# A change to a kernel

A Trainium2 kernel in raw Bass. Each change is traced through the code before it is run; then its result is given, and at the end why.

## The inputs

From the reference program:

~~~python
D_MODEL = 1024
BATCH = 1
SEQ = 128
DEPTH = 2
DEC_BATCH = 1
DEC_SEQ = 512
PAST_LEN = 128
GRID_W = 64
N_EVEN = (DEPTH + 1) // 2
N_ODD = DEPTH // 2
NORM_EPS = 1e-6
GDN_HEADS = 4
GDN_DK = 128
GDN_DV = 128
GDN_CONV_W = 5
GDN_CHUNK = 64
HY_CH = 512
HY_ORDER = 2
HY_CONV_W = 3
HY_EMB = 33
HY_BANDS = (HY_EMB - 1) // 2
HY_FILTER_HIDDEN = 64
HY_DECAY_TARGET = 1e-2
HY_SHORT_DECAY_PCT = 0.3
HY_LONG_DECAY_PCT = 1.5
GQA_HEADS = 4
GQA_KV_HEADS = 2
GQA_HEAD_DIM = 128
MLA_HEADS = 4
MLA_Q_RANK = 256
MLA_KV_RANK = 128
MLA_NOPE_DIM = 128
MLA_ROPE_DIM = 64
MLA_V_DIM = 128
ROPE_THETA = 10000.0
Q_BLOCK = 128
GDN_QK_W = GDN_HEADS * GDN_DK
GDN_W = GDN_HEADS * GDN_DV
EVEN_SPLITS = (GDN_QK_W, GDN_QK_W, GDN_W, 2 * GDN_HEADS, 2 * GDN_HEADS, GDN_W, HY_CH, HY_CH, HY_CH, HY_CH)
EVEN_IN = sum(EVEN_SPLITS)
EVEN_MIX = GDN_W + HY_CH
GQA_W = GQA_HEADS * GQA_HEAD_DIM
GQA_KV_W = GQA_KV_HEADS * GQA_HEAD_DIM
MLA_W = MLA_HEADS * MLA_V_DIM
ODD_IN = sum(ODD_SPLITS)
~~~

The reference program's inputs, by name, type and shape:

~~~text
x_prompt: float32 [1, 128, 1024]
x_sample: float32 [1, 512, 1024]
state_gdn_fwd: float32 [1, 1, 4, 128, 128]
state_gdn_bwd: float32 [1, 1, 4, 128, 128]
cache_gqa_k: float32 [1, 1, 128, 2, 128]
cache_gqa_v: float32 [1, 1, 128, 2, 128]
cache_mla_ckv: float32 [1, 1, 128, 128]
cache_mla_kpe: float32 [1, 1, 128, 64]
c: float32 [1, 1024]
c_ctx: float32 [1024]
mod_w: float32 [2, 1024, 3072]
mod_b: float32 [2, 3072]
pre_norm_g: float32 [2, 1024]
post_norm_g: float32 [2, 1024]
even_in_w: float32 [1, 1024, 4112]
gdn_conv_w: float32 [1, 5, 1536]
gdn_a_log: float32 [1, 2, 4]
gdn_dt_bias: float32 [1, 2, 4]
gdn_norm_g: float32 [1, 128]
hyena_conv_w: float32 [1, 3, 1536]
hyena_conv_b: float32 [1, 1536]
hyena_ffn_w1: float32 [1, 33, 64]
hyena_ffn_b1: float32 [1, 64]
hyena_ffn_w2: float32 [1, 64, 64]
hyena_ffn_b2: float32 [1, 64]
hyena_ffn_w3: float32 [1, 64, 2048]
hyena_sin_freq: float32 [1, 2, 64]
hyena_bias: float32 [1, 2, 512]
even_out_w: float32 [1, 1024, 1024]
odd_in_w: float32 [1, 1024, 2496]
gqa_q_norm_g: float32 [1, 128]
gqa_k_norm_g: float32 [1, 128]
mla_q_norm_g: float32 [1, 256]
mla_q_up: float32 [1, 256, 768]
mla_kv_norm_g: float32 [1, 128]
mla_kv_up: float32 [1, 128, 1024]
odd_out_w: float32 [1, 1024, 1024]
~~~

## The kernel

This version passes the check below. Parts that the changes do not touch are left out, as marked.

~~~python
import math
from contextlib import ExitStack
import numpy as np
import concourse.bass as bass
from concourse import mybir
F32 = mybir.dt.float32
I32 = mybir.dt.int32
ALU = mybir.AluOpType
ACT = mybir.ActivationFunctionType
AXX = mybir.AxisListType.X
P = 128
D = 1024
KD = D // P
LS, LP = 512, 128
NT = (LS + LP) // P
TS = LS // P
TP = TS
TOK = LS + LP
H = 4
# ... lines 20 to 24 left out
RQ, RKV, ROPE = 256, 128, 64
WC = 256
WSLOTS = 3
ZPAD = TOK + 8
CMW = TOK + 4
CMP = LS + 4
BASE = 16
LEVELS = [16, 32, 64]
# ... lines 33 to 44 left out
FILLS = [("film", 2), ("vectors", 2), ("film2", 2), ("filt0", 2 * NT), row((0, 0)), ("filt1", 2 * NT),
# ... lines 46 to 69 left out
def fill_starts(fills):
    start, at = {}, 0
    for name, n in fills:
        start[name] = at
        at += n
# ... lines 75 to 79 left out
def unit_fills(at):
# ... lines 81 to 84 left out
    for kind, u in order:
        n = {"s": 5, "t": 5, "p": 1}[kind] if UNITS[u][0] == "sample" else 1
        table[u] = dict(table[u] or {}, **{kind: at})
        at += n
        if kind == "p" and u in GATE_UNITS:
            table[u]["g"] = at
            at += 2
    return table
def inverse_fills(start):
# ... lines 94 to 97 left out
    for n, tiles in enumerate(GROUPS):
        groups.append({"tiles": tiles, "chains": [(t, d) for t in tiles for d in range(2)], "T1": start[f"inv{n}"],
                       "levels": [start[f"inv{n}_{l}"] for l in range(len(LEVELS))]})
# ... lines 101 to 103 left out
def constants():
# ... lines 105 to 119 left out
    half = np.arange(P) + 0.5
    ang = 2 * np.pi * ((times[:, None] * half[None, :]) % (2 * n)) / (2 * n)
# ... lines 122 to 125 left out
    for name, n in (("", LS), ("_p", LP)):
        order = times if n == LS else np.arange(n)
        if n == LP:
            ang = 2 * np.pi * ((np.arange(n)[:, None] * half[None, :]) % (2 * n)) / (2 * n)
# ... lines 130 to 132 left out
        tt = np.linspace(0.0, 1.0, n, dtype=f32)[:, None]
# ... lines 134 to 141 left out
    for width in (128, ROPE):
        r = width // 2
        half = r // 2
        inv = (10000.0 ** (-np.arange(half, dtype=f32) * 2.0 / r)).astype(f32)
# ... lines 146 to 153 left out
def program(nc, a, out, consts):
    start = fill_starts(FILLS)
    ctx = ExitStack()
    with ctx:
        def sb(name, shape, dt=F32):
            return ctx.enter_context(nc.sbuf_tensor(name, shape, dt))
        def sem(name):
            return ctx.enter_context(nc.semaphore(name))
        ps = ctx.enter_context(nc.psum_tensor("ps", [P, BANKS, 512], F32))
        ctx.enter_context(nc.allow_non_contiguous_dma("small parameter vectors"))
        hT = sb("hT", [P, KD, TOK])
        mix = sb("mix", [P, 8, TOK])
# ... lines 166 to 169 left out
        one = sb("one", [P, 1])
        ones = one[:, :].broadcast_to([P, P])
# ... lines 172 to 189 left out
        def view(at, *shape):
            n = int(np.prod(shape))
            v = phase[:, at:at + n]
# ... lines 193 to 212 left out
        w3 = mflat[:, 2560:2560 + 2048].rearrange("p (o s c) -> p o s c", o=2, s=2)
        pos_rows, skip_rows = view(18944, TOK), view(19584, 1024)
        rows = view(26120, 256)
        abw, ab_parts = view(26120, KD, 32), view(26640, TOK)
        film_w = view(26376, 264)
        h2, turns, turns_f = view(26640, TOK), view(27280, TOK), view(27920, TOK)
# ... lines 219 to 224 left out
        qT, kT = view(7680, H, TOK), view(10240, H, TOK)
# ... lines 226 to 245 left out
        base = [[pflat[:, at:at + BASE * n].rearrange("p (h c) -> p h c", h=n) for at in (192, 192 + BASE * n)]
                for n in TH]
        bases = [pflat[:, 192:192 + 2 * BASE * n].rearrange("p (h c) -> p h c", h=2 * n) for n in TH]
        part = [[pflat[:, at:at + BASE * n].rearrange("p (h c) -> p h c", h=n) for at in (576, 768)] for n in TH]
# ... lines 250 to 254 left out
        rr, vn, S, Sp = dec[0], dec[1], gm0[0], gm0[1]
# ... lines 256 to 264 left out
        oq, ok = view(13056, H, TOK), view(15616, 2, TOK + P)
        mqT, ckvT = view(17152, 2, TOK), view(18432, TOK + P)
        qnT, qpT = view(19200, H, TOK), view(21760, H, TOK)
        qpe, knT = view(24320, NT, WC), view(25600, H, TOK + P)
        vm, kpT = hflat[:, 0:3072].rearrange("p (t n) -> p t n", t=NT + 1), hflat[:, 3072:3072 + TOK + P]
# ... lines 270 to 281 left out
        film_col = sem("film_col")
# ... lines 283 to 285 left out
        tap_in = sem("tap_in")
# ... lines 287 to 291 left out
        ab_in = sem("ab_in")
        state_in = sem("state_in")
        odd_in = sem("odd_in")
        stored = sem("stored")
# ... lines 296 to 301 stand in the diff
        taps_ready = sem("taps_ready")
        scond_ready = sem("scond_ready")
        cond_zero = sem("cond_zero")
        mod_ready = sem("mod_ready")
# ... lines 306 to 327 left out
        U1_ready = sem("U1_ready")
# ... lines 329 to 362 left out
        last_U = [g["levels"][-1] + 2 * len(g["chains"]) - 1 for g in inv_groups]
        def bank(f):
            return ps[:, f % BANKS, :]
        def wait_full(eng, f):
            eng.wait_ge(bank_full[f % BANKS], f // BANKS + 1)
        def wait_free(eng, f):
            if f >= BANKS:
                eng.wait_ge(bank_free[f % BANKS], f // BANKS)
        def wait_drained(eng, f):
            eng.wait_ge(bank_free[f % BANKS], f // BANKS + 1)
        def full(f):
            return bank_full[f % BANKS]
        def free(f):
            return bank_free[f % BANKS]
# ... lines 377 to 380 left out
        def toks(t):
            return slice(t * P, t * P + P)
        def cols(t):
            return slice(t * P, t * P + P) if t < TS else slice(CMP, CMP + P)
        def halves(ap, b):
            return ap.rearrange("p (h n two b) -> p h n two b", h=H, two=2, b=b)
        def chunk_list():
# ... lines 388 to 394 left out
            columns = [c0 + WC * half for c0 in (HV0, HX10, HX20) for half in range(2)]
# ... lines 396 to 399 left out
            for half, f in enumerate(hy_gates):
                lst.append((even, HG0 + WC * half, WC, f + 2))
# ... lines 402 to 409 left out
            for n, c0 in enumerate((GQ0, GQ0 + WC, GK0, GK0 + WC, MQ0, MQ0 + WC)):
                lst.append((odd, c0, WC if n < 5 else RKV + ROPE, in_f[n][NT - 1]))
                if n < len(LAST):
                    lst.append(modulation_chunk(LAST[n]))
            for j, c0 in enumerate((GG0, GG0 + WC, MG0, MG0 + WC)):
                lst.append((odd, c0, WC, start["in_g"] + 3 * j + 2))
# ... lines 416 to 425 left out
        for _, _, _, last in chunks[len(EARLY):z1_at - 4]:
# ... lines 427 to 431 left out
        slot_of += [2, 1, 0, 1, WSLOTS - 1, WSLOTS - 1]
        slot_of += range(WSLOTS + 1)
        slot_of += [i % WSLOTS for i in range(len(chunks) - len(slot_of))]
# ... lines 435 to 445 stand in the diff
            def load_chunk(i):
                w, c0, n, last = chunks[i]
                if last == out_f[0][4 * (NT - 1)]:
                    wait_full(sp, last_U[-1])
                earlier = [n_ for n_ in range(i) if slot_of[n_] == slot_of[i]]
                if earlier:
# ... lines 452 to 461 stand in the diff
            load_chunk(0)
            sp.dma_start(dft, consts["k_dft"].rearrange("(t p) n -> p t n", p=P)).then_inc(dft_in, 16)
            sp.dma_start(dneg, consts["k_dneg"]).then_inc(dft_in, 16)
            sp.dma_start(dft_p, consts["k_dft_p"]).then_inc(dft_in, 16)
            load_chunk(1)
            load_chunk(2)
            sp.dma_start(x[:, 0:TS, :], a["x_sample"][0].rearrange("(t p) d -> p t d", p=P)).then_inc(x_in, 16)
            sp.dma_start(x[:, TP, :], a["x_prompt"][0]).then_inc(x_in, 16)
            for i in range(3, len(chunks)):
                load_chunk(i)
            for t in range(NT):
                sp.wait_ge(x_ready, NT + t + 1)
                dst = out["y_sample"][0, toks(t), :] if t < TS else out["y_prompt"][0]
                sp.dma_start(dst, x[:, t, :]).then_inc(y_stored, 16)
            sp.wait_ge(y_stored, 16 * NT)
        @block.gpsimd
        def _(pool):
            steps = [0]
            def chained(ins):
                steps[0] += 1
                ins.then_inc(pool_step, 1)
                pool.wait_ge(pool_step, steps[0])
            nc.gpsimd.memset(one[:, :], 1.0).then_inc(const_ok, 1)
            nc.gpsimd.memset(eps[:, 0:1], EPS).then_inc(const_ok, 1)
            nc.gpsimd.memset(eps[:, 1:2], EPS * P).then_inc(const_ok, 1)
# ... lines 487 to 493 left out
            pool.dma_start(r2[0:60, :], a["gdn_conv_w"].rearrange("l j (r c) -> (l j r) c", c=P)).then_inc(rows_in, 16)
            pool.dma_start(r2[60:96, :], a["hyena_conv_w"].rearrange("l j (r c) -> (l j r) c", c=P))\
                .then_inc(rows_in, 16)
# ... lines 497 to 515 stand in the diff
                    .then_inc(ready, 1)
            for t in range(NT):
                pool.wait_ge(sq_ready, t + 1)
                inverse_roots(stat[:, 1, t:t + 1], stat[:, 0, t:t + 1], D, rstd_ready)
# ... lines 520 to 539 left out
            for t in range(NT):
                for d in range(2):
                    pool.wait_ge(expd, 2 * t + d + 1)
                    m_incl = masks[:, 2 * d * P:2 * d * P + P].unsqueeze(1).broadcast_to([P, H, P])
# ... lines 544 to 550 left out
            pool.wait_ge(U1_ready, 2 * NT)
            def root_heads(n):
                pool.wait_ge(oss_ready, n + 1)
                st = slice(4 * NORM_ORDER[n], 4 * NORM_ORDER[n] + 4)
                inverse_roots(stat[:, 1, st], stat[:, 0, st], P, orstd_ready)
            for i, s in enumerate(SCAN[:-1]):
                for d in range(2):
# ... lines 558 to 560 left out
                    nc.gpsimd.tensor_tensor(kd[:, d, :].rearrange("p (h c) -> p h c", h=H),
                                            k_tm[:, t, :].rearrange("p (h c) -> p h c", h=H),
                                            gsm[:, KDF, t, 4 * d:4 * d + 4].unsqueeze(2).broadcast_to([P, H, P]),
                                            ALU.mult).then_inc(kd_ready, 1)
                if i == 0:
                    wait_full(pool, last_U[-1])
                    pool.wait_ge(acol_ready, 3)
                    for n in range(2 * KD):
                        nc.gpsimd.tensor_tensor(diag0[:, n, :], ident[:, :],
                                                gcol_l[0][:, n % KD, n // KD:n // KD + 1].broadcast_to([P, P]),
# ... lines 571 to 573 left out
                if i == 1:
                    wait_drained(pool, scan_fill(start, 0, 7))
                    for n, nm in enumerate(("new_gdn_fwd", "new_gdn_bwd")):
                        pool.dma_start(out[nm][0, 0].rearrange("h k v -> k h v"),
# ... lines 578 to 592 left out
            for n, nm in enumerate(("gqa_q_norm_g", "gqa_k_norm_g", "mla_kv_norm_g")):
                pool.dma_start(g_rows[:, n, :], a[nm].broadcast_to([P, P])).then_inc(odd_in, 16)
# ... lines 595 to 614 left out
            for n in range(2 * KD):
                if n == KD:
                    wait_full(pool, units[GATE_UNITS[0]]["g"] + 1)
                nc.gpsimd.tensor_tensor(diag1[:, n % KD, :], ident[:, :],
                                        gcol_l[1][:, n % KD, n // KD:n // KD + 1].broadcast_to([P, P]),
# ... lines 620 to 624 left out
        def _(act):
            steps = [0]
            def chained(ins):
                steps[0] += 1
                ins.then_inc(act_step, 1)
                act.wait_ge(act_step, steps[0])
# ... lines 631 to 639 left out
                nc.scalar.activation(sqs_l[layer], x[:, t, :], ACT.Square, accum_out=stat[:, 0, t:t + 1])\
                    .then_inc(sq_ready, 1)
            act.dma_start(pos_rows[0:33, 0:LS], consts["k_pos"]).then_inc(film_in, 16)
# ... lines 643 to 654 stand in the diff
            def take_modulation_rows(which):
                for group in (EARLY, LATE):
                    if which in group[2:]:
                        wait_full(act, col_f[group[group.index(which) - 2]])
# ... lines 659 to 664 stand in the diff
            nc.scalar.activation(vec1[:, :], bank(f)[:, 0:99], ACT.Copy).then_inc(free(f), 1)
            wait_full(act, f + 1)
            nc.scalar.activation(vec2[:, :], bank(f + 1)[:, 0:108], ACT.Copy).then_inc(free(f + 1), 1)
            wait_drained(act, f + 1)
# ... lines 669 to 674 stand in the diff
            def take_even(f, dst):
                wait_full(act, f)
                nc.scalar.activation(dst, bank(f), ACT.Copy).then_inc(free(f), 1)
            def scale_x(t):
                act.wait_ge(rstd_ready, t + 1)
                nc.scalar.activation(x[:, t, :], x[:, t, :], ACT.Copy, scale=stat[:, 1, t:t + 1])\
# ... lines 681 to 704 left out
            def modulate_x(layer, places):
                for n in places:
# ... lines 707 to 711 left out
                    for k in range(4):
                        c = 0 if t < TS else 1
                        ins = nc.scalar.activation(hT[:, k, toks(t)], bank(f)[:, k * P:k * P + P],
                                                   ACT.Identity, bias=modc_l[layer][:, k, c:c + 1],
                                                   scale=acol_l[layer][:, k, c:c + 1])
                    ins.then_inc(free(f), 1)
            modulate_x(0, range(NT))
            def take_gates(f, m0):
# ... lines 720 to 723 left out
                nc.scalar.activation(mix[:, m0:m0 + 2, LS:TOK],
# ... lines 725 to 746 left out
            for n in range(5):
                take_rows(hy_rows[n], n, LATE[2 * n:2 * n + 2])
                if n == 0:
                    for g, at in enumerate((slice(0, LS), slice(LS, TOK))):
                        f = start["ab"] + g
                        wait_full(act, f)
                        nc.scalar.activation(ab_parts[:, at], bank(f)[:, 0:at.stop - at.start], ACT.Copy)\
# ... lines 754 to 766 left out
            nc.scalar.activation(gsm[:, T1, :, :], gsm[:, T1, :, :], ACT.Ln, bias=1.0)
            nc.scalar.activation(alog, alog, ACT.Exp)
            nc.scalar.activation(gsm[:, BE, :, :], ab[:, :, 8:16], ACT.Exp, scale=-1.0).then_inc(g_act, 1)
# ... lines 770 to 773 left out
            def take_decays(t):
                for d in range(2):
# ... lines 776 to 779 left out
                    for h in range(H):
                        ins = nc.scalar.activation(dec[t % 2][:, d, h * P:h * P + P], bank(f)[:, h * P:h * P + P],
                                                   ACT.Relu, bias=gsm[:, CS, t, 4 * d + h:4 * d + h + 1], scale=-1.0)
                    ins.then_inc(free(f), 1)
                    wait_drained(act, f)
                    nc.scalar.activation(dec[t % 2][:, d, :], dec[t % 2][:, d, :], ACT.Exp, scale=-1.0)\
# ... lines 786 to 801 left out
            act.wait_ge(const_ok, 3)
            chained(nc.scalar.activation(stat[:, 1, :], stat[:, 0, :], ACT.Ln, scale=float(P), bias=eps[:, 1:2]))
            chained(nc.scalar.activation(gsm[:, T3, :, 0:4], gsm[:, T3, :, 0:4], ACT.Ln, bias=eps[:, 0:1]))
            nc.scalar.activation(stat[:, 1, :], stat[:, 1, :], ACT.Exp, scale=-0.5)
            nc.scalar.activation(gsm[:, T3, :, 0:4], gsm[:, T3, :, 0:4], ACT.Exp, scale=-0.5).then_inc(rinv_ready, 1)
# ... lines 807 to 818 left out
            take_turned(start["tr_v"], v_tm)
            for n, g in enumerate(inv_groups):
                chains, nch = g["chains"], len(g["chains"])
                for m, (t, d) in enumerate(chains):
# ... lines 823 to 828 stand in the diff
                        wait_full(act, f)
                        nc.scalar.activation(Uinv[:, 2 * t + d, :], bank(f), ACT.Copy).then_inc(free(f), 1)
                for m, (t, d) in enumerate(chains):
                    f = g["levels"][-1] + nch + m
                    wait_full(act, f)
                    rows_d = slice(64 * d, 64 * d + 64)
                    nc.scalar.activation(halves(Uinv[rows_d, 2 * t + d, :], 64)[:, :, 0, 1 - d, :],
                                         bank(f)[rows_d, 0:256].rearrange("p (h c) -> p h c", h=H), ACT.Copy)\
# ... lines 837 to 846 stand in the diff
                wait_drained(act, scan_fill(start, step, 9))
                if n >= 2:
                    act.wait_ge(oss_ready, n - 1)
# ... lines 850 to 908 left out
            nc.scalar.activation(ostat[:, 1, :, :], ostat[:, 1, :, :], ACT.Exp, scale=-0.5).then_inc(oinv_ready, 1)
            for j in range(4):
                take_gates(start["in_g"] + 3 * j, 2 * j)
            for t in range(NT + 1):
                f = start["tr_att"] + 3 * t
                if t < NT:
# ... lines 915 to 918 left out
                    for k in range(2):
                        ins = nc.scalar.activation(mqT[:, k, toks(t)], bank(f)[:, (2 + k) * P:(3 + k) * P], ACT.Copy,
                                                   scale=vec1[:, 97 + k:98 + k])
# ... lines 922 to 933 left out
            for n, dst in ((0, qnT),):
# ... lines 935 to 940 left out
                nc.scalar.activation(dst[:, :, LS:TOK], bank(f).rearrange("p (h c) -> p h c", h=H), ACT.Copy)\
# ... lines 942 to 950 left out
            for g in range(2):
                f = start["k_nope"] + H + g
                wait_full(act, f)
                nc.scalar.activation(knT[:, 2 * g:2 * g + 2, LS:TOK + P],
# ... lines 955 to 964 left out
            def exponentials(u):
                kind, h = UNITS[u]
                scale = (P if h < 4 else P + ROPE) ** -0.5
# ... lines 968 to 972 left out
                for g in range(4):
                    act.wait_ge(max_ready, 4 * u + g + 1)
                    keys = slice(LS, 640) if kind == "sample" else slice(0, P)
                    if kind == "sample":
                        nc.scalar.activation(prob[u % 2][:, g, 0:LS], bank(f + 1 + g), ACT.Exp, scale=scale,
                                             bias=nmax[:, u % 2, g:g + 1], accum_out=ssum[:, u % 2, 0, g:g + 1])\
                            .then_inc(free(f + 1 + g), 1)
                    ins = nc.scalar.activation(prob[u % 2][:, g, keys], bank(f)[:, g * P:g * P + P], ACT.Exp,
                                               scale=scale, bias=nmax[:, u % 2, g:g + 1],
# ... lines 982 to 1004 left out
        def _(pe):
            def mm(o, l, r, first=True, last=True):
                return nc.tensor.matmul(o, l, r, start=first, stop=last)
            idn = ident[:, :]
            def keep_busy(f, n):
                wait_free(pe, f)
                for _ in range(n):
                    mm(bank(f), idn, masks[:, :])
            def spread_gates(f0, ns, diag, ready):
                pe.wait_ge(diag_ready, ready)
                for i, n in enumerate(ns):
                    f = f0 + i
                    wait_free(pe, f)
                    for k in range(4):
                        ins = mm(bank(f)[:, k * P:k * P + P], ones, diag[:, 4 * (n % (diag.shape[1] // 4)) + k, :])
# ... lines 1020 to 1031 left out
            def turn_modulation(which):
                f = col_f[which]
                wait_free(pe, f)
                wait_drained(pe, row_f[which])
# ... lines 1036 to 1045 stand in the diff
            f = start["vectors"]
# ... lines 1047 to 1052 stand in the diff
            wait_free(pe, f)
# ... lines 1054 to 1059 stand in the diff
            for o in range(2):
                for t in range(NT):
                    for s in range(2):
                        f = start[f"filt{o}"] + 2 * t + s
                        wait_free(pe, f)
                        mm(bank(f), h2[:, toks(t)], w3[:, o, s, :]).then_inc(full(f), 1)
# ... lines 1066 to 1086 left out
            pe.wait_ge(const_ok, 1)
# ... lines 1088 to 1108 left out
            def project_cm(f, pair=()):
# ... lines 1110 to 1126 left out
                for m in range(2):
                    for k in range(KD):
                        ins = mm(bank(f + 2)[:, m * P:m * P + P], w[:, k, m * P:m * P + P], hT[:, k, LS:TOK],
# ... lines 1130 to 1142 left out
            def parity_cols(t):
                return slice(t, LS, 4) if t < TS else cols(t)
# ... lines 1145 to 1148 left out
            def gather_ab():
                pe.wait_ge(ab_in, 48)
                for n, at in enumerate((slice(0, LS), slice(LS, TOK))):
                    f = start["ab"] + n
                    wait_free(pe, f)
                    for k in range(KD):
                        q = 32 * (k % 4)
                        ins = nc.tensor.matmul(bank(f)[q:q + 32, 0:at.stop - at.start], abw[:, k, :], hT[:, k, at],
# ... lines 1157 to 1232 left out
            def sum_decays(t):
                for d in range(2):
                    f = sum_f[t] + d
                    wait_free(pe, f)
                    for h in range(H):
                        ins = mm(bank(f)[:, h * P:h * P + P],
                                 gsm[:, GE, t, 4 * d + h:4 * d + h + 1].broadcast_to([P, P]),
# ... lines 1240 to 1256 left out
            pe.wait_ge(const_ok, 1)
# ... lines 1258 to 1261 left out
            mm(bank(f)[:, 40:80], ones, gsm[:, GE, :, :]).then_inc(full(f), 1)
# ... lines 1263 to 1285 left out
            for g in inv_groups:
                chains, nch = g["chains"], len(g["chains"])
                keep_busy(g["T1"], 5 if g is inv_groups[1] else 3)
                for n, (t, d) in enumerate(chains):
                    pe.wait_ge(U1_ready, 2 * t + d + 1)
# ... lines 1291 to 1336 left out
            wait_drained(pe, last_U[-1])
            for i, s in enumerate(SCAN):
                fs = [scan_fill(start, i, k) for k in range(10)]
                St = Sp if s == TP else S
                tt = [s, s if s == TP else TS - 1 - s]
                for d in range(2 if i else 0):
                    if i > 1:
                        wait_drained(pe, scan_fill(start, i - 1, 6 + d))
                    elif d == 0:
                        pe.wait_ge(state_in, 32)
# ... lines 1347 to 1461 left out
            for h in range(H):
                for k in range(2):
                    ins = mm(bank(f)[:, h * P:h * P + P], qw[:, k, h, 0:P], mqT[:, k, LS:TOK], k == 0, k == 1)
# ... lines 1465 to 1475 left out
            for g in range(2):
                f = start["k_nope"] + H + g
                wait_free(pe, f)
                for h in range(2):
                    ins = mm(bank(f)[:, h * WC:h * WC + WC], kw[:, 2 * g + h, 0:P], ckvT[:, LS:TOK + P])
# ... lines 1481 to 1495 left out
            def scores(u):
# ... lines 1497 to 1503 left out
                if kind == "sample":
# ... lines 1505 to 1508 left out
                    for g in range(4):
                        wait_free(pe, f + 1 + g)
                        product(bank(f + 1 + g), h0, toks(g), slice(0, LS)).then_inc(full(f + 1 + g), 1)
# ... lines 1512 to 1557 left out
        def _(dve):
            steps = [0]
            def chained(ins):
                steps[0] += 1
                ins.then_inc(dve_step, 1)
                dve.wait_ge(dve_step, steps[0])
            tt, ts, stt = nc.vector.tensor_tensor, nc.vector.tensor_scalar, nc.vector.scalar_tensor_tensor
# ... lines 1565 to 1567 left out
                steps[0] += 1
                ins.then_inc(dve_step, 1)
                return steps[0]
            two_pi = 2.0 * math.pi
# ... lines 1572 to 1589 stand in the diff
            nc.vector.memset(h2[64:128, 0:1], 0.0)
            nc.vector.memset(h2[64:128, LS:LS + 1], 0.0).then_inc(h2_ready, 1)
            def take_modulation(which):
# ... lines 1593 to 1599 left out
                tt(to, to, vec1[:, 24 * layer + 2 * j:24 * layer + 2 * j + 2].unsqueeze(2).broadcast_to([P, 2, 2]),
# ... lines 1601 to 1618 left out
            def scale_factors(layer):
                stt(acol_l[layer][:, :, :], modc_l[layer][:, 8:16, :], 1.0,
                    vec1[:, 48 + 8 * layer:56 + 8 * layer].unsqueeze(2).broadcast_to([P, KD, 2]),
                    ALU.add, ALU.mult).then_inc(acol_ready, 1)
            def gate_factors(layer):
                tt(gcol_l[layer][:, :, :], modc_l[layer][:, 16:24, :],
                   vec1[:, 64 + 8 * layer:72 + 8 * layer].unsqueeze(2).broadcast_to([P, KD, 2]),
                   ALU.mult).then_inc(acol_ready, 1)
            def split_pairs(pairs):
                low = []
                for first, second, lo, hi, swap in pairs:
# ... lines 1630 to 1633 left out
                    low.append(mark(tt(hi, a, b, ALU.subtract)))
                for (first, second, lo, hi, swap), done in zip(pairs, low):
# ... lines 1636 to 1660 left out
            def modulate_x(layer, places):
                for n in places:
# ... lines 1663 to 1665 left out
                    for k in range(4, KD):
                        c = 0 if t < TS else 1
                        ins = ts(hT[:, k, toks(t)], bank(f)[:, (k - 4) * P:(k - 4) * P + P],
# ... lines 1669 to 1672 left out
            def convolve(f, width, w0, b0, dst, m0):
                wait_drained(dve, f + 2)
                for m in range(2):
                    o = dst[:, m0 + m, :]
                    for j in range(width):
                        src = pad[:, m, 2 - width // 2 + j:2 - width // 2 + j + CMW]
                        w = vec2[:, w0 + 12 * j + m0 + m:w0 + 12 * j + m0 + m + 1]
                        if j == 0 and b0 is None:
                            chained(ts(o, src, w, None, ALU.mult))
                        elif j == 0:
                            chained(ts(o, src, w, vec2[:, b0 + m0 + m:b0 + m0 + m + 1], ALU.mult, ALU.add))
                        elif j < width - 1:
                            chained(stt(o, src, w, o, ALU.mult, ALU.add))
                        else:
                            stt(o, src, w, o, ALU.mult, ALU.add).then_inc(conv_ready, 1)
# ... lines 1688 to 1707 left out
            for o in range(2):
# ... lines 1709 to 1719 left out
                lower, upper = slice(0, 2), slice(2, 4)
# ... lines 1721 to 1726 left out
                for half in (upper, lower):
                    p, q = YP[:, half, :], YQ[:, half, :]
                    real, imag = specP[o][:, half, :], specQ[o][:, half, :]
# ... lines 1730 to 1737 left out
                    dve.wait_ge(Y_ready, 3 * o + (1 if half is upper else 2))
# ... lines 1739 to 1768 left out
                else:
# ... lines 1770 to 1779 left out
                    tt(mix[:, 4:8, LS:TOK], hy_x2[:, :, CMP:CMP + LP], mix[:, 4:8, LS:TOK], ALU.mult)\
                        .then_inc(hy_done, 1)
            dve.wait_ge(hy_done, 5)
            chained(tt(gsm[:, T0, :, :], ab[:, :, 0:8], dtb.unsqueeze(1).broadcast_to([P, NT, 8]), ALU.add))
            chained(ts(gsm[:, T1, :, :], gsm[:, T0, :, :], -1.0, None, ALU.mult))
            tt(gsm[:, T1, :, :], gsm[:, T0, :, :], gsm[:, T1, :, :], ALU.min).then_inc(g_chain, 1)
            dve.wait_ge(g_act, 1)
            chained(stt(gsm[:, GE, :, :], gsm[:, T0, :, :], 0.0, gsm[:, T1, :, :], ALU.max, ALU.add))
            stt(gsm[:, GE, :, :], gsm[:, GE, :, :], -1.0, alog.unsqueeze(1).broadcast_to([P, NT, 8]),
                ALU.mult, ALU.mult).then_inc(g_ready, 1)
            chained(ts(gsm[:, BE, :, :], gsm[:, BE, :, :], 1.0, None, ALU.add))
# ... lines 1791 to 1820 left out
            chained(ts(gsm[:, NEG, :, :], gsm[:, EG, :, :], -1.0, None, ALU.mult))
            sum_heads(1)
            dve.wait_ge(rinv_ready, 1)
            for t in range(NT):
                tt(heads(q_tm[:, t, :]), heads(q_tm[:, t, :]),
                   stat[:, 1, 4 * t:4 * t + 4].unsqueeze(2).broadcast_to([P, H, P]), ALU.mult).then_inc(normed, 1)
                tt(heads(k_tm[:, t, :]), heads(k_tm[:, t, :]),
                   gsm[:, T3, t, 0:4].unsqueeze(2).broadcast_to([P, H, P]), ALU.mult).then_inc(normed, 1)
            convolve_qkv(5)
            def take_keys(t):
                f = key_f[t]
                wait_full(dve, f)
                for d in range(2):
                    dve.wait_ge(masked, 2 * t + d + 1)
                    for h in range(H):
                        ins = stt(LT[t][:, d, h * P:h * P + P], bank(f)[:, h * P:h * P + P],
# ... lines 1837 to 1845 left out
            def invert_blocks(n):
# ... lines 1847 to 1853 left out
                chained(ts(near[n], strip[n][:, :, BASE:2 * BASE], high_half, None, ALU.mult))
                chained(stt(near[n], strip[n][:, :, 0:BASE], low_half, near[n], ALU.mult, ALU.add))
                ins = nc.vector.tensor_copy(bases[n], unit16.unsqueeze(1).broadcast_to([P, 2 * th, BASE]))
# ... lines 1857 to 1859 left out
                for s_ in range(BASE - 1):
                    made = []
                    for d in range(2):
                        e = s_ if d == 0 else BASE - 1 - s_
                        later = slice(e + 1, BASE) if d == 0 else slice(0, e)
                        w = BASE - 1 - s_
                        dve.wait_ge(dve_step, done[d])
                        made.append(mark(tt(part[n][d][:, :, 0:w], base[n][d][:, :, e:e + 1].broadcast_to([P, th, w]),
                                            spread(n, e)[:, :, later], ALU.mult)))
                    for d in range(2):
                        e = s_ if d == 0 else BASE - 1 - s_
                        later = slice(e + 1, BASE) if d == 0 else slice(0, e)
# ... lines 1872 to 1876 left out
                for i, t in enumerate(tiles):
                    for d in range(2):
                        tt(Uinv[:, 2 * t + d, :].rearrange("p (h k c) -> p h k c", h=H, c=BASE),
                           base[n][d][:, H * i:H * i + H, :].unsqueeze(2).broadcast_to([P, H, P // BASE, BASE]),
                           block_mask.rearrange("p (k c) -> p k c", c=BASE).unsqueeze(1)
                           .broadcast_to([P, H, P // BASE, BASE]), ALU.mult).then_inc(U1_ready, 1)
            def merge_level(g, l):
                chains, nch = g["chains"], len(g["chains"])
                fl, b = g["levels"][l], LEVELS[l]
                for m, (t, d) in enumerate(chains):
                    wait_full(dve, fl + m)
                    at = 160 + 64 * (len(LEVELS) * d + l)
                    stt(Xl[t][:, d, :].rearrange("p (h c) -> p h c", h=H),
                        bank(fl + m)[:, 0:256].rearrange("p (h c) -> p h c", h=H), -1.0,
                        levels[:, at:at + 64].unsqueeze(1).broadcast_to([P, H, 64]), ALU.mult, ALU.mult)\
# ... lines 1892 to 1908 left out
            wait_full(dve, last_U[-1])
            dve.wait_ge(o_zero, 1)
            def sum_squares(n):
                dve.wait_ge(osq_ready, n + 1)
                st = slice(4 * NORM_ORDER[n], 4 * NORM_ORDER[n] + 4)
                nc.vector.tensor_reduce(stat[:, 0, st], heads(pflat[:, (n % 2) * 512:(n % 2) * 512 + 512]), AXX,
                                        ALU.add).then_inc(oss_ready, 1)
            def norm_heads(n):
                t = NORM_ORDER[n]
                dve.wait_ge(orstd_ready, n + 1)
                tt(heads(o_acc[:, t, :]), heads(o_acc[:, t, :]),
                   stat[:, 1, 4 * t:4 * t + 4].unsqueeze(2).broadcast_to([P, H, P]), ALU.mult).then_inc(on_ready, 1)
            for i, s in enumerate(SCAN):
                if i == 1:
                    dve.wait_ge(state_in, 32)
                fs = [scan_fill(start, i, k) for k in range(10)]
                St = Sp if s == TP else S
# ... lines 1926 to 1928 left out
                for d in range(2 if i else 0):
                    f = fs[d]
                    wait_full(dve, f)
                    for h in range(H):
                        ins = stt(rr[:, d, h * P:h * P + P], bank(f)[:, h * P:h * P + P], sc(NEG, d, h),
                                  v_tm[:, tl[d], h * P:h * P + P], ALU.mult, ALU.add)
                    ins.then_inc(free(f), 1)
                for d in range(2 if i else 0):
                    f = fs[2 + d]
                    wait_full(dve, f)
                    for h in range(H):
                        oh = o_acc[:, tl[d], h * P:h * P + P]
                        ins = stt(oh, bank(f)[:, h * P:h * P + P], sc(EG, d, h), oh, ALU.mult, ALU.add)
                    ins.then_inc(free(f), 1)
                    wait_drained(dve, f)
                for d in range(2):
                    f = fs[4 + d]
                    wait_full(dve, f)
                    tt(heads(vn[:, d, :]), heads(bank(f)),
                       gsm[:, BE, tl[d], 4 * d:4 * d + 4].unsqueeze(2).broadcast_to([P, H, P]), ALU.mult)\
                        .then_inc(free(f), 1)
                for d in range(2 if i < NT - 1 else 0):
# ... lines 1951 to 1954 left out
                    for h in range(H if i else 0):
                        Sh = St[:, d, h * P:h * P + P]
                        ins = stt(Sh, Sh, sc(GL, d, h), bank(f)[:, h * P:h * P + P], ALU.mult, ALU.add)
# ... lines 1958 to 1967 left out
            def take_heads(n):
# ... lines 1969 to 1971 left out
                stt(mv, heads(bank(f)), vec1[:, 96:97], mv, ALU.mult, ALU.mult).then_inc(free(f), 1)
# ... lines 1973 to 1982 left out
            def post_norm(layer, n, t):
                y = y_l[layer]
                dve.wait_ge(yrstd_ready, NT * layer + n + 1)
                chained(stt(y[:, t, :], y[:, t, :], yst[:, 1, t:t + 1], gb_l[layer][:, 0 if t < TS else 1, :],
# ... lines 1987 to 1990 left out
            for n, t in enumerate(NORM_ORDER):
# ... lines 1992 to 1997 left out
                ts(xn[:, t, :], x[:, t, :], stat[:, 1, t:t + 1], None, ALU.mult).then_inc(xn_ready, 1)
# ... lines 1999 to 2003 left out
            ts(ostat[:, 0, :, 0:7], ostat[:, 0, :, 0:7], 1.0 / P, EPS, ALU.mult, ALU.add)
            ts(ostat[:, 0, :, 7:8], ostat[:, 0, :, 7:8], 1.0 / RQ, EPS, ALU.mult, ALU.add).then_inc(osum_ready, 1)
# ... lines 2006 to 2046 left out
            def maxima(u):
                kind, h = UNITS[u]
                scale = (P if h < 4 else P + ROPE) ** -0.5
# ... lines 2050 to 2058 left out
                else:
                    wait_full(dve, f)
                    chained(nc.vector.tensor_reduce(smax[:, u % 2, 0, :], heads(bank(f)), AXX, ALU.max))
                    ts(nmax[:, u % 2, :], smax[:, u % 2, 0, :], -scale, None, ALU.mult).then_inc(max_ready, 4)
# ... lines 2063 to 2075 left out
            def gate_output(u):
# ... lines 2077 to 2081 left out
                else:
                    tt(mix[:, h:h + 4, LS:TOK], heads(bank(f)), mix[:, h:h + 4, LS:TOK], ALU.mult).then_inc(free(f), 1)
# ... lines 2084 to 2106 left out
    arrays, ins, outs, tables = {}, {}, {}, {}
# ... lines 2108 to 2110 left out
        ins[name] = nc.dram_tensor(f"in_{name}", v.shape, mybir.dt.from_np(v.dtype), kind="ExternalInput").ap()
# ... lines 2112 to 2119 left out
~~~

## The check

Each version is built for the chip and then run in the instruction-level simulator with its race detector on. The run must end, and the outputs must be finite and agree with the reference within bounds. A version can fail by a data race, a semaphore race, a deadlock, NaN or inf, wrong values, a read of memory that it has not written, or a refusal by the build. The simulator fills memory that was never written with NaN and refuses most reads of bytes that still belong to an earlier tile.

## Change 1, to the kernel above

~~~diff
--- before.py
+++ after.py
@@ -296,6 +296,9 @@
         y_stored = sem("y_stored")
         const_ok = sem("const_ok")
         arg_ready = sem("arg_ready")
+        col_ready = sem("col_ready")
+        film_ready = sem("film_ready")
+        turn_ready = sem("turn_ready")
         sin_ready = sem("sin_ready")
         h2_ready = sem("h2_ready")
         w3_ready = sem("w3_ready")
@@ -435,11 +438,10 @@
         block = ctx.enter_context(nc.Block())
         @block.sync
         def _(sp):
+            w3_in = a["hyena_ffn_w3"][0].rearrange("k (o s c) -> k o s c", o=2, s=2)
             for half in range(2):
-                at = slice(64 * half, 64 * half + 64)
-                sp.dma_start(film_w[at, 258:260], a["hyena_sin_freq"][0].rearrange("l c -> c l")).then_inc(film_col, 16)
-                sp.dma_start(film_w[at, 256:257], a["hyena_ffn_b1"][0].rearrange("(c o) -> c o", o=1))\
-                  .then_inc(film_col, 16)
+                for sign in range(2):
+                    sp.dma_start(w3[64 * half:64 * half + 64, :, sign, :], w3_in[:, :, half, :]).then_inc(tap_in, 16)
             r1 = rows[:, 0:128]
             sp.dma_start(r1[80:88, :], a["c"].rearrange("l (r c) -> (l r) c", c=P)).then_inc(cond_in, 16)
             sp.dma_start(r1[88:96, :], a["c_ctx"].rearrange("(r c) -> r c", c=P)).then_inc(cond_in, 16)
@@ -452,10 +454,6 @@
                     wait_full(sp, chunks[earlier[-1]][3])
                 sp.dma_start(wchunk(i)[:, :, 0:n], w[:, c0:c0 + n].rearrange("(k p) n -> p k n", p=P))\
                   .then_inc(w_landed[slot_of[i]], 16)
-            w3_in = a["hyena_ffn_w3"][0].rearrange("k (o s c) -> k o s c", o=2, s=2)
-            for half in range(2):
-                for sign in range(2):
-                    sp.dma_start(w3[64 * half:64 * half + 64, :, sign, :], w3_in[:, :, half, :]).then_inc(tap_in, 16)
             sp.dma_start(window[:, 0:TS, :], consts["k_window"].rearrange("(t p) n -> p t n", p=P)).then_inc(window_in, 16)
             sp.dma_start(window[:, TP, :], consts["k_window_p"]).then_inc(window_in, 16)
             sp.dma_start(skip_rows[0:1, :], a["hyena_bias"].rearrange("l o c -> l (o c)")).then_inc(window_in, 16)
@@ -497,19 +495,20 @@
             pool.dma_start(r2[96:108, :], a["hyena_conv_b"].rearrange("l (r c) -> (l r) c", c=P)).then_inc(rows_in, 16)
             nc.gpsimd.memset(scond[:, :, :], 0.0).then_inc(cond_zero, 1)
             pool.wait_ge(cond_zero, 1)
+            pool.wait_ge(tap_in, 16 * 4)
+            nc.gpsimd.tensor_scalar(w3[64:128, :, 1, :], w3[64:128, :, 1, :], -1.0, None, ALU.mult)\
+                .then_inc(w3_ready, 1)
             pool.dma_start(idft, consts["k_idft"].rearrange("(t p) n -> p t n", p=P)).then_inc(idft_in, 16)
             pool.dma_start(idft_p, consts["k_idft_p"].rearrange("(t p) n -> p t n", p=P)).then_inc(idft_in, 16)
             pool.dma_start(masks[:, :], consts["k_masks"]).then_inc(idft_in, 16)
             wait_full(pool, start["vectors"] + 1)
+            pool.wait_ge(w3_ready, 1)
             nc.gpsimd.memset(abw, 0.0).then_inc(cond_zero, 1)
             pool.wait_ge(cond_zero, 2)
             pool.dma_start(abw[:, :, 0:16], a["even_in_w"][0][:, AB0:AB0 + 16].rearrange("(k p) n -> p k n", p=P))\
                 .then_inc(ab_in, 16)
             pool.dma_start(dtb, a["gdn_dt_bias"].rearrange("l a b -> l (a b)").broadcast_to([P, 8])).then_inc(ab_in, 16)
             pool.dma_start(alog, a["gdn_a_log"].rearrange("l a b -> l (a b)").broadcast_to([P, 8])).then_inc(ab_in, 16)
-            pool.wait_ge(tap_in, 16 * 4)
-            nc.gpsimd.tensor_scalar(w3[64:128, :, 1, :], w3[64:128, :, 1, :], -1.0, None, ALU.mult)\
-                .then_inc(w3_ready, 1)
             def inverse_roots(dst, src, n, ready):
                 chained(nc.gpsimd.tensor_scalar(src, src, 1.0 / n, EPS, ALU.mult, ALU.add))
                 nc.gpsimd.tensor_tensor(dst, src, eps[:, 2:3].broadcast_to([P, src.shape[1]]), ALU.pow)\
@@ -643,12 +642,27 @@
             act.dma_start(film_w[0:33, 0:128].rearrange("k (r c) -> k r c", r=2),
                           a["hyena_ffn_w1"][0].unsqueeze(1).broadcast_to([33, 2, 64])).then_inc(film_in, 16)
             act.dma_start(pos_rows[0:33, LS:TOK], consts["k_pos_p"]).then_inc(film_in, 16)
+            for half in range(2):
+                at = slice(64 * half, 64 * half + 64)
+                act.dma_start(film_w[at, 256:257], a["hyena_ffn_b1"][0].rearrange("(c o) -> c o", o=1))\
+                   .then_inc(film_col, 16)
+                act.dma_start(film_w[at, 258:260], a["hyena_sin_freq"][0].rearrange("l c -> c l")).then_inc(film_col, 16)
             act.dma_start(ident[:, :], consts["k_ident"]).then_inc(ident_in, 16)
             act.dma_start(film_w[0:64, 128:256].rearrange("k (r c) -> k r c", r=2),
                           a["hyena_ffn_w2"][0].unsqueeze(1).broadcast_to([64, 2, 64])).then_inc(film2_in, 16)
             for half in range(2):
                 act.dma_start(film_w[64 * half:64 * half + 64, 257:258],
                               a["hyena_ffn_b2"][0].rearrange("(c o) -> c o", o=1)).then_inc(film2_in, 16)
+            def take_film(layer):
+                act.wait_ge(col_ready, layer + 1)
+                for n, (c0, c1) in enumerate(((0, LS), (LS, TOK))):
+                    f = start[("film", "film2")[layer]] + n
+                    wait_full(act, f)
+                    if n == 1:
+                        act.wait_ge(turn_ready, 2 * layer + 1)
+                    nc.scalar.activation(h2[:, c0:c1], bank(f)[:, 0:c1 - c0], ACT.Identity,
+                                         scale=film_w[:, 258 + layer:259 + layer],
+                                         bias=film_w[:, 262 + layer:263 + layer]).then_inc(film_ready, 1)
             def take_sine(layer):
                 act.wait_ge(arg_ready, layer + 1)
                 nc.scalar.activation(h2, h2, ACT.Sin).then_inc(sin_ready, 1)
@@ -659,6 +673,7 @@
                 f = row_f[which]
                 wait_full(act, f)
                 nc.scalar.activation(rows_at[which], bank(f)[:, 0:WC], ACT.Copy).then_inc(free(f), 1)
+            take_film(0)
             take_sine(0)
             f = start["vectors"]
             wait_full(act, f)
@@ -669,6 +684,7 @@
             act.wait_ge(cond_zero, 1)
             for n, cond in enumerate((vec1[:, 80:88], vec1[:, 88:96])):
                 nc.scalar.activation(scond[:, :, n], cond, ACT.Silu).then_inc(scond_ready, 1)
+            take_film(1)
             take_sine(1)
             for j in range(3):
                 take_modulation_rows((0, j))
@@ -823,6 +839,11 @@
                     f = g["T1"] + m
                     wait_full(act, f)
                     nc.scalar.activation(Tinv[t][:, d, :], bank(f), ACT.Copy).then_inc(free(f), 1)
+                if n == 1:
+                    act.wait_ge(U1_ready, 2 * NT)
+                    for d, nm in enumerate(("state_gdn_fwd", "state_gdn_bwd")):
+                        act.dma_start(S[:, d, :].rearrange("p (h v) -> p h v", h=H),
+                                      a[nm][0, 0].rearrange("h k v -> k h v")).then_inc(state_in, 16)
                 for l in range(len(LEVELS) - 1):
                     for m, (t, d) in enumerate(chains):
                         f = g["levels"][l] + 2 * nch + m
@@ -837,10 +858,6 @@
                         .then_inc(free(f), 1)
                 if n == 0:
                     take_gates(start["in_z0"], 0)
-            wait_drained(act, last_U[-1])
-            for d, nm in enumerate(("state_gdn_fwd", "state_gdn_bwd")):
-                act.dma_start(S[:, d, :].rearrange("p (h v) -> p h v", h=H),
-                              a[nm][0, 0].rearrange("h k v -> k h v")).then_inc(state_in, 16)
             def square_heads(n):
                 t = NORM_ORDER[n]
                 step = {TP: 0, 1: 3, 2: 3, 0: 4, 3: 4}[t]
@@ -1036,10 +1053,17 @@
                 for m in range(2):
                     ins = nc.tensor.transpose(bank(f)[:, m * P:m * P + P], rows_at[which][:, m * P:m * P + P], idn)
                 ins.then_inc(full(f), 1)
+            def keep_warm(f, n):
+                wait_free(pe, f)
+                for _ in range(n):
+                    mm(bank(f), ones, one[:, :].broadcast_to([P, LS]))
+            pe.wait_ge(const_ok, 1)
+            keep_warm(start["film"], 2)
             pe.wait_ge(film_in, 16 * 3)
             f = start["film"]
             mm(bank(f)[:, 0:LS], film_w[0:33, 0:128], pos_rows[0:33, 0:LS]).then_inc(full(f), 1)
             mm(bank(f + 1)[:, 0:LP], film_w[0:33, 0:128], pos_rows[0:33, LS:TOK]).then_inc(full(f + 1), 1)
+            keep_warm(start["vectors"], 3)
             pe.wait_ge(rows_in, 16 * 8)
             pe.wait_ge(cond_in, 32)
             pe.wait_ge(ident_in, 16)
@@ -1047,6 +1071,7 @@
             nc.tensor.transpose(bank(f)[:, 0:99], rows[0:99, 0:128], ident[0:99, 0:99]).then_inc(full(f), 1)
             nc.tensor.transpose(bank(f + 1)[:, 0:108], rows[0:108, 128:256], ident[0:108, 0:108])\
                 .then_inc(full(f + 1), 1)
+            keep_warm(start["film2"], 1)
             pe.wait_ge(sin_ready, 1)
             pe.wait_ge(film2_in, 16 * 3)
             f = start["film2"]
@@ -1054,6 +1079,7 @@
             mm(bank(f)[:, 0:LS], film_w[0:64, 128:256], h2[0:64, 0:LS]).then_inc(full(f), 1)
             wait_free(pe, f + 1)
             mm(bank(f + 1)[:, 0:LP], film_w[0:64, 128:256], h2[0:64, LS:TOK]).then_inc(full(f + 1), 1)
+            keep_warm(start["filt0"], 4)
             pe.wait_ge(h2_ready, 1)
             pe.wait_ge(tap_in, 16 * 4)
             pe.wait_ge(w3_ready, 1)
@@ -1572,18 +1598,28 @@
             hi = float(np.float32(np.round(two_pi * 1024) / 1024))
             lo = two_pi - hi
             dve.wait_ge(film_col, 16 * 4)
+            ts(film_w[:, 260:262], film_w[:, 258:260], 1.0 / two_pi, None, ALU.mult)
             for layer in range(2):
                 if layer == 1:
                     dve.wait_ge(film2_in, 16 * 3)
-                for n, (c0, c1) in enumerate(((0, LS), (LS, TOK))):
-                    f = start[("film", "film2")[layer]] + n
+                tt(film_w[:, 262 + layer:263 + layer], film_w[:, 256 + layer:257 + layer],
+                   film_w[:, 258 + layer:259 + layer], ALU.mult).then_inc(col_ready, 1)
+                dve.wait_ge(col_ready, layer + 1)
+                pieces = [(start[("film", "film2")[layer]] + n, c0, c1) for n, (c0, c1) in enumerate(((0, LS), (LS, TOK)))]
+                for n in (1, 0):
+                    f, c0, c1 = pieces[n]
                     wait_full(dve, f)
-                    ts(h2[:, c0:c1], bank(f)[:, 0:c1 - c0], film_w[:, 256 + layer:257 + layer],
-                       film_w[:, 258 + layer:259 + layer], ALU.add, ALU.mult).then_inc(free(f), 1)
+                    if n == 0:
+                        dve.wait_ge(film_ready, 2 * layer + 1)
+                    ts(turns[:, c0:c1].bitcast(I32), bank(f)[:, 0:c1 - c0], film_w[:, 256 + layer:257 + layer],
+                       film_w[:, 260 + layer:261 + layer], ALU.add, ALU.mult).then_inc(turn_ready, 1)
+                dve.wait_ge(turn_ready, 2 * layer + 2)
+                chained(nc.vector.tensor_copy(turns_f[:, :], turns[:, :].bitcast(I32)))
+                dve.wait_ge(film_ready, 2 * layer + 2)
+                for f, c0, c1 in pieces:
+                    stt(h2[:, c0:c1], turns_f[:, c0:c1], -hi, h2[:, c0:c1], ALU.mult, ALU.add).then_inc(free(f), 1)
+                for f, c0, c1 in pieces:
                     wait_drained(dve, f)
-                chained(ts(turns[:, :].bitcast(I32), h2[:, :], 1.0 / two_pi, None, ALU.mult))
-                chained(nc.vector.tensor_copy(turns_f[:, :], turns[:, :].bitcast(I32)))
-                chained(stt(h2[:, :], turns_f[:, :], -hi, h2[:, :], ALU.mult, ALU.add))
                 chained(stt(h2[:, :], turns_f[:, :], -lo, h2[:, :], ALU.mult, ALU.add))
                 ts(h2[:, :], h2[:, :], 3.1415925, -3.1415925, ALU.min, ALU.max).then_inc(arg_ready, 1)
             dve.wait_ge(sin_ready, 2)
~~~

### Trace

1. The hunks, in order.
 - Semaphores: `col_ready`, `film_ready` and `turn_ready` are added.
 - SP: the four `film_col` DMAs leave, and the four `w3` DMAs (`tap_in`) move to the front.
 - Pool: the in-place negation of `w3[64:128, :, 1, :]` moves ahead of the idft loads, and `pool.wait_ge(w3_ready, 1)` is added before the `abw` memset.
 - ACT: it issues the four `film_col` DMAs and gains `take_film`, called for layers 0 and 1.
 - ACT: the `S` state loads move from after `wait_drained(act, last_U[-1])` into `if n == 1`, behind `U1_ready >= 2 * NT`.
 - PE: `keep_warm` is called on fills film, vectors, film2 and filt0.
 - DVE: the sine argument is built from `turns` (DVE, from PSUM) and `h2` (ACT, from PSUM), with `film_w` columns 260 to 263 as new scalars.

2. Do the `w3` loads still meet their waits? There are 2 * 2 DMAs of 16, so 64 in all. Pool and PE wait for `16 * 4`. `w3` sits in `mflat` 2560..4608, and the old SP code also loaded it with no wait on a consumer, so its region was already free at start. The negation touches partitions 64..127 after all 64 have landed, and PE waits for `w3_ready` 1. Closed.

3. Can Pool now block something? It waits for `tap_in` after the `scond` memset has incremented `cond_zero`. The SP DMAs behind `tap_in` are first on SP and depend on nothing. ACT's `cond_zero` 1 is already given. The idft loads start later, but no `w3` load waits for them. `cond_zero` goes 1, then 2 after `abw`. Closed.

4. Is `film_w` wide and written enough? `view(26376, 264)` spans 26376..26640, and columns 260..263 lie inside it; `h2` begins at 26640. Columns 256 and 258:260 come from four DMAs over both 64-partition halves, so `film_col` reaches 64, which DVE awaits. Column 257 comes under `film2_in` 48 (one `w2` load and two `b2` loads), awaited before layer 1's product. Column 262 or 263 is written by the `tt` that increments `col_ready`, before ACT's `take_film` reads it. ACT's read of 258 or 259 is ordered through DVE's `film_col` wait followed by `col_ready`.

5. Is column 260 read stale? `ts(film_w[:, 260:262], ...)` carries no increment. The next Vector instruction is the `tt` with `.then_inc(col_ready, 1)`, followed by `dve.wait_ge(col_ready, layer + 1)`. The Trainium skill's VectorE page says that a wait or one intervening op removes the stale scalar read, and the PSUM page gives the Vector queue as strict FIFO. Both the intervening op and a wait on a later instruction stand here. For layer 1 much more separates them. Closed.

6. ACT and DVE now both read the film banks. Do they collide? The PSUM page makes even read against read in one bank and quadrant an error.
 - Layer 0 has fills 0 and 1. DVE takes n=1 first (bank 1) while ACT takes n=0 (bank 0).
 - ACT's n=1 waits for `turn_ready` 1, which DVE's read of bank 1 gives. DVE's n=0 waits for `film_ready` 1, which ACT's read of bank 0 gives.
 - Layer 1 has fills 4 and 5, with waits `turn_ready` 3 and `film_ready` 3. Totals after layer 0 are 2 and 2, so 3 is the first piece of layer 1.
 Each engine's first read waits on neither of the other's counters from the same layer, so no cycle exists. Only DVE increments `turn_ready`, and only ACT `film_ready`. Closed.

7. Is a bank freed too early or counted wrongly? `stt(h2[:, c0:c1], ...).then_inc(free(f), 1)` comes after `film_ready` 2 * layer + 2 and `turn_ready` 2 * layer + 2, so all four reads are complete. One increment per fill remains, as before. The loop of `wait_drained(dve, f)` covers both `stt`s before the `-lo` step rewrites `h2`. Closed.

8. Layer 1 writes `h2` while PE may read it? ACT writes `h2[:, 0:512]` after `wait_full` of fill 4, whose matmul reads `h2[0:64, 0:LS]`. It writes 512..639 after fill 5, whose matmul reads those columns. The layer 0 sine precedes both through `sin_ready`. DVE's layer 1 `stt`s wait for ACT's writes. `turns` is rewritten after the chained `tensor_copy`; `turns_f` after the chained `-lo` `stt`. The copy reads all 640 columns, both pieces written. Closed.

9. Do the values agree? ACT forms freq * x + freq * b, with the bias column 262 + layer equal to b * freq. DVE's integer is (x + b) * (freq / 2pi). The two may choose different integers only near a half turn. The argument then passes pi by rounding error, and the clamp at 3.1415925 bounds it; sine there is close to zero either way. The int conversion is the same kind as before. No value fault.

10. `keep_warm`: `one` is ready since `const_ok` 1 comes from the first Pool memset, whose increment is the first on that semaphore. `start` gives film 0, vectors 2, film2 4, filt0 6. With 8 banks of 512 fp32 (the PSUM size), the fills 0, 2, 4 and 6 need no free wait. The matmuls write banks 0, 2, 4 and 6, with no increment, before the real product of the same fill on PE. The real product starts with `start=True` and overwrites. Readers wait for `full`, whose increment comes from the real product, in program order after. No other engine uses those banks then: bank 0 is warmed before the film product, and film2 is bank 4. The broadcast operand `[P, LS]` is 512 columns, one bank. Closed.

11. ACT order for a deadlock: `take_film(0)`, `take_sine(0)`, vectors, silu, `take_film(1)`. DVE layer 0 needs `film_col` (issued before on ACT) and fills 0 and 1. PE's vectors fill needs rows, cond and ident, none of which comes after `take_film`. PE's film2 needs `sin_ready` 1, given before ACT's vectors. DVE's layer 1 needs `film2_in`, issued earlier. Closed.

12. State loads: can ACT hang on `U1_ready` 10 inside n == 1? PE, before each T1 product, does `pe.wait_ge(U1_ready, 2 * t + d + 1)`, and ACT has first taken every T1 fill of group 1. If group 1 holds tile 4, the wait is already met. `part` at 576 and 768 allows BASE * n <= 192, so n <= 12, at most three tiles a group; five tiles fit two groups. `GROUPS` itself is left out. DVE's `invert_blocks` supplies all ten. `state_in` reaches 32 once; PE and DVE both wait for 32.

13. Does the earlier DMA overwrite live data in `S`? `S` is `gm0[0]`, while `rr` and `vn` are `dec[0]` and `dec[1]`. The definition of `gm0` is left out. `LT` feeds the strips of `invert_blocks`, so key products precede `U1_ready` 10. A consumer later in the merge levels would race, but no printed line in `merge_level` (`Xl`, `levels`, bank) names it. Scan step 0 is the prompt if `SCAN` begins with TP, using `Sp`. The printed lines show no conflict; this stays the least certain point.

14. Weighing. Film banks, `h2`, the scalars, counts and warm-up banks all close. The riskiest new access on printed lines is the pair of PSUM readers, closed by `act.wait_ge(turn_ready, 2 * layer + 1)` and `dve.wait_ge(film_ready, 2 * layer + 1)`. The remaining risk is a race of the state DMA with an unseen user of `gm0[0]`, guarded by `act.wait_ge(U1_ready, 2 * NT)`. The forecast is that the version passes.

Verdict before the run: it passes the check (chance of passing: 80 in 100).

### Result

The version passed the check. It also gave the right result on a Trainium2 chip.

## Why change 1 passed

A near version failed with a data race:

~~~text
PsumBankConflict: PSUM bank conflict (core 0): Activation READ(ps) and the earlier DVE READ(ps) both use PSUM bank 0, partitions 0-31, and nothing orders them: the earlier instruction is DVE instruction #3 and engine Activation is only synchronized with DVE instructions through #2.
[cut]
~~~

From that version to this one:

~~~diff
--- before.py
+++ after.py
@@ -299,4 +299,5 @@
         col_ready = sem("col_ready")
         film_ready = sem("film_ready")
+        turn_ready = sem("turn_ready")
         sin_ready = sem("sin_ready")
         h2_ready = sem("h2_ready")
@@ -502,4 +503,5 @@
             pool.dma_start(masks[:, :], consts["k_masks"]).then_inc(idft_in, 16)
             wait_full(pool, start["vectors"] + 1)
+            pool.wait_ge(w3_ready, 1)
             nc.gpsimd.memset(abw, 0.0).then_inc(cond_zero, 1)
             pool.wait_ge(cond_zero, 2)
@@ -657,4 +659,6 @@
                     f = start[("film", "film2")[layer]] + n
                     wait_full(act, f)
+                    if n == 1:
+                        act.wait_ge(turn_ready, 2 * layer + 1)
                     nc.scalar.activation(h2[:, c0:c1], bank(f)[:, 0:c1 - c0], ACT.Identity,
                                          scale=film_w[:, 258 + layer:259 + layer],
@@ -1603,9 +1607,12 @@
                 dve.wait_ge(col_ready, layer + 1)
                 pieces = [(start[("film", "film2")[layer]] + n, c0, c1) for n, (c0, c1) in enumerate(((0, LS), (LS, TOK)))]
-                for f, c0, c1 in pieces:
+                for n in (1, 0):
+                    f, c0, c1 = pieces[n]
                     wait_full(dve, f)
-                    ins = ts(turns[:, c0:c1].bitcast(I32), bank(f)[:, 0:c1 - c0], film_w[:, 256 + layer:257 + layer],
-                             film_w[:, 260 + layer:261 + layer], ALU.add, ALU.mult)
-                chained(ins)
+                    if n == 0:
+                        dve.wait_ge(film_ready, 2 * layer + 1)
+                    ts(turns[:, c0:c1].bitcast(I32), bank(f)[:, 0:c1 - c0], film_w[:, 256 + layer:257 + layer],
+                       film_w[:, 260 + layer:261 + layer], ALU.add, ALU.mult).then_inc(turn_ready, 1)
+                dve.wait_ge(turn_ready, 2 * layer + 2)
                 chained(nc.vector.tensor_copy(turns_f[:, :], turns[:, :].bitcast(I32)))
                 dve.wait_ge(film_ready, 2 * layer + 2)
~~~

The riskiest place is the pair of film banks, which DVE and ACT now both read from PSUM. The Trainium skill's PSUM page says that two engines on one bank and quadrant at once raise a collision, reads against reads included.

In this version the two engines start on different banks and cross over by semaphore. In layer 0, ACT reads bank 0 while DVE reads bank 1. ACT turns to bank 1 only after `act.wait_ge(turn_ready, 2 * layer + 1)`. DVE turns to bank 0 only after `dve.wait_ge(film_ready, 2 * layer + 1)`. Layer 1 repeats this on fills 4 and 5 with the value 3.

In the near version DVE ran `for f, c0, c1 in pieces`, so both engines took fill 0 first; after `col_ready` each waited only for the matmul through `wait_full`, and nothing ordered the two reads. The message names that: `Activation READ(ps)` and `DVE READ(ps)` on bank 0, partitions 0-31, with ACT synchronized only through DVE instruction #2. Counting the printed instructions, #3 is likely the first `ts` into `turns`, and #2 the `tt` that increments `col_ready`. The reversed order `for n in (1, 0)` and the two waits remove the overlap.

The new `pool.wait_ge(w3_ready, 1)` also differs, but the message does not concern it.

The trace in hindsight. Step 6 decided it: it named the read-against-read hazard and the two waits that order each bank. Two clauses are inexact, without changing a conclusion. Step 6 says that each engine's first read waits on none of the other's counters from the same layer, but ACT's first read waits for `col_ready`, which DVE increments; DVE gives it before its own reads, so there is still no cycle. Step 10 says that the real product starts with `start=True`, but the vectors fills are written by `nc.tensor.transpose`, whose flags are not printed; the PSUM page says only that a transpose of 1- or 2-byte elements overwrites whatever its flag, so for these fp32 ones the correct result is the evidence. Step 7's order also holds, since `.then_inc(free(f), 1)` follows all four reads. Step 10 leans on 8 banks, though the value of `BANKS` is left out; the message's bank 0 fits fill 0 only. Steps 12 and 13 rest on left-out lines: `GROUPS`, `gm0` and `SCAN`. The pass settles for the simulator that the earlier load of `S` meets no unordered access and that `U1_ready` 10 causes no hang. The correct chip result is one observation for the device.

To carry over. When a change makes a second engine read the same quadrant of a PSUM bank, check that a semaphore orders the two reads; waiting for the matmul alone does not, and the PSUM page counts two reads of one bank and quadrant at once as a collision.
